# A change to a kernel

A Trainium2 kernel in raw Bass. Each change is traced through the code before it is run; then its result is given, and at the end why.

## The inputs

From the reference program:

~~~python
D_MODEL = 1024
BATCH = 1
SEQ = 512
DEPTH = 1
CHUNK = 64
Q_BLOCK = 128
EPS = 1e-6
DN_HEADS = 8
DN_DK = 128
DN_DV = 128
DN_CONV = 4
MLA_HEADS = 8
MLA_NOPE = 128
MLA_ROPE = 64
MLA_DV = 128
MLA_KV_RANK = 256
ROPE_THETA = 10000.0
D_FF = 2816
FFN_CONV = 3
DN_QK = DN_HEADS * DN_DK
DN_V = DN_HEADS * DN_DV
MLA_QD = MLA_HEADS * (MLA_NOPE + MLA_ROPE)
MLA_VD = MLA_HEADS * MLA_DV
IN_SPLITS = (DN_QK, DN_QK, DN_V, DN_V, DN_HEADS, DN_HEADS, MLA_QD, MLA_KV_RANK, MLA_ROPE, D_MODEL, D_MODEL)
D_IN = DN_QK * 2 + DN_V * 2 + DN_HEADS * 2 + MLA_QD + MLA_KV_RANK + MLA_ROPE + 2 * D_MODEL
PLE_DIM = 256
BRANCH_WIDTH = D_MODEL // 2
N_BRANCH = 4
SG_BLOCK = 128
SG_GROUPS = 4
SG_WIDTH = BRANCH_WIDTH
GLA_HEADS = 4
GLA_DK = 64
GLA_DV = BRANCH_WIDTH // GLA_HEADS
GLA_RANK = 16
GLA_TAU = 16.0
ATT_HEADS = 8
ATT_HD = BRANCH_WIDTH // ATT_HEADS
ATT_BAND = 9
MAX_REL = 256
REL_TABLE = CHUNK + MAX_REL
CONV_WIDTH = BRANCH_WIDTH
CONV_K = 31
D_FF_2 = 4 * D_MODEL
def setup_inputs(seed=0):
    out = dict(first_inputs(seed))
    for name, value in second_inputs(seed + 1).items():
        if name != "x":
            out[name + "_2"] = value
    return out
def setup_inputs(seed=0):
    import zlib
    import numpy as np
    out = dict(_drawn_inputs(seed))
    spreads = {}
    factors = {'norm1_w': 8.0,
     'dn_norm_w': 8.0,
     'mla_kv_norm_w': 8.0,
     'mla_w_uk': 3.143,
     'mla_q_norm_w': 8.0,
     'mla_k_norm_w': 8.0,
     'norm2_w': 7.398,
     'ffn_conv_b': 26.603,
     'sg_ln_g_2': 35.832,
     'sg_ln_b_2': 64.0,
     'gla_b_a_2': 16.563,
     'gla_norm_g_2': 31.984,
     'conv_dw_b_2': 70.896,
     'conv_ln_g_2': 200.0,
     'conv_ln_b_2': 200.0,
     'b_gate_2': 51.735,
     'norm3_g_2': 200.0,
     'b_ple_gate_2': 200.0,
     'norm1_g_2': 5.079,
     'sg_b_2': 25.296,
     'gla_w_a2_2': 4.927,
     'att_rel_bias_2': 31.533,
     'norm2_g_2': 8.0,
     'p_2': 8.0,
     'w_ple_gate_2': 8.0,
     'w_ple_2': 8.0}
    for name, (base, spread) in spreads.items():
        noise = np.random.default_rng([zlib.crc32(name.encode()), seed]).standard_normal(out[name].shape)
        drawn = base * np.exp(spread * noise) if base else spread * noise
        out[name] = __import__('jax').numpy.asarray(drawn.astype(out[name].dtype))
    for name, factor in factors.items():
        out[name] = (out[name] * factor).astype(out[name].dtype)
    return out
~~~

## The kernel

This version passes the check below. Parts that the changes do not touch are left out, as marked.

~~~python
from contextlib import ExitStack
import numpy as np
import concourse.bass as bass
from concourse import mybir
P = 128
S = 512
NT = 57
F32 = mybir.dt.float32
I32 = mybir.dt.int32
F32R = mybir.dt.float32r
ALU = mybir.AluOpType
ACT = mybir.ActivationFunctionType
AX = mybir.AxisListType.X
EPS = 1e-6
C_ID, C_ONE, C_P, C_HS, C_NA, C_NB, C_AM, C_LV, C_SEL, C_COL = 0, 128, 256, 384, 640, 768, 896, 960, 1728, 2752
NCONST = C_COL + 16
K_EPS, K_QB, K_INV, K_ONE, K_HPI, K_ZERO = 0, 1, 2, 3, 4, 5
# ... lines 18 to 46 left out
class Queue:
    def __init__(self, sem):
        self.sem, self.n, self.items, self.seen = sem, 0, [], {}
# ... lines 50 to 54 left out
    def do(self, fn, after=(), sig=True):
# ... lines 56 to 58 left out
        self.items.append(("i", fn, self.sem if sig else None, 1))
        return (self.sem, self.n) if sig else None
    def dma(self, out, in_, ch, after=()):
        self.wait(after)
        ch.n += 16
        self.items.append(("i", lambda e: e.dma_start(out, in_), ch.sem, 16))
        return (ch.sem, ch.n)
# ... lines 66 to 73 left out
class Channel:
    def __init__(self, sem):
        self.sem, self.n = sem, 0
# ... lines 77 to 84 left out
class Ring:
    def __init__(self, bufs):
        self.bufs, self.free, self.at = bufs, [None] * len(bufs), 0
        self.held = [False] * len(bufs)
    def get(self):
        n = len(self.bufs)
        i = next(j % n for j in range(self.at, self.at + n) if not self.held[j % n])
        self.at = i + 1
        self.held[i] = True
        return i, self.bufs[i], self.free[i]
    def put(self, i, tok):
        self.free[i] = tok
        self.held[i] = False
# ... lines 98 to 101 left out
def both(*gens):
    gens = list(gens)
# ... lines 104 to 112 left out
        for _ in g:
            pass
def weave(main, side, n_main, n_side):
    live = [True, True]
    acc = 0.0
    while live[0] or live[1]:
        if live[0]:
            try:
                next(main)
            except StopIteration:
                live[0] = False
        acc += n_side / n_main
        while live[1] and (acc >= 1 or not live[0]):
            acc -= 1
            try:
                next(side)
            except StopIteration:
                live[1] = False
# ... lines 131 to 134 left out
class Weights:
# ... lines 136 to 138 left out
        self.sp, self.ac, self.low_queue = sp, ac, low_queue
        self.loaded, self.parted, self.k = {}, {}, 0
        self.nd = self.ns = 0
    def load(self):
        split, kk, n, parts = self.order[self.nd]
        i, buf, fr = self.raw.get()
# ... lines 145 to 149 left out
    def part(self):
        split, kk, n, parts = self.order[self.ns]
        if split:
            i, buf, v, tok = self.loaded.pop(self.ns)
# ... lines 154 to 164 left out
        for _ in range(min(3, len(self.order or ()))):
            self.load()
        for _ in range(min(2, len(self.order or ()))):
            self.part()
    def get(self, split, kk, n, parts):
        k = self.k
        self.k += 1
        self.seen.append((split, kk, n, parts))
        if self.order is None or len(self.order) <= k:
            self.order = self.seen
        while self.nd <= k:
            self.load()
        while self.ns <= k:
            self.part()
        while self.nd < min(k + 5, len(self.order)) and not all(self.raw.held):
            self.load()
        while self.ns < min(k + 3, self.nd) and not (self.order[self.ns][0] and all(self.high.held)):
            self.part()
        return self.parted.pop(k) if split else self.loaded.pop(k)
def build(nc, D, out, order):
    ctx = ExitStack()
    with ctx:
        def sb(name, shape, dt=F32):
            return ctx.enter_context(nc.sbuf_tensor(name, shape, dt))
        def sem(name):
            return ctx.enter_context(nc.semaphore(name))
        CST = sb("cst", [P, NCONST])
        RAW = sb("wraw", [P, 3, 1024])
# ... lines 193 to 198 left out
        COL = sb("colv", [P, 5, P])
        MOD = sb("mod", [P, 64])
        SM = sb("small", [P, 512])
# ... lines 202 to 208 left out
        A = over("arena", 0, NT, F32)
# ... lines 210 to 217 left out
        pe, ve, ac, po, sp = (Queue(sem(f"s_{n}")) for n in ("pe", "ve", "ac", "po", "sp"))
        nch = [0]
        def channel():
            nch[0] += 1
            return Channel(sem(f"dma{nch[0]}"))
        ident = CST[:, C_ID:C_ID + P]
        ones = CST[:, C_ONE:C_ONE + P]
        def kcol(k, n=P):
            return CST[0:n, C_COL + k:C_COL + k + 1]
        PL = Ring([PS[i] for i in range(3)])
        PA = Ring([PS[i] for i in range(3, 8)])
        SR = Ring([SCR[:, i, :] for i in range(NSC)])
        low_share = [3]
        W = Weights(order, [RAW[:, i, :] for i in range(3)], [channel() for _ in range(3)],
# ... lines 232 to 234 left out
        def mm(o, l, r, start, stop, after=(), sig=False):
            return pe.do(lambda e: e.matmul(o, l, r, start=start, stop=stop), after, sig)
        def tr(o, i, after=(), sig=False, n=P):
            return pe.do(lambda e: e.transpose(o, i, CST[0:n, C_ID:C_ID + n]), after, sig)
        def act(o, i, f, after=(), bias=0.0, scale=1.0, accum=None):
            kw = {} if accum is None else {"accum_out": accum}
            return ac.do(lambda e: e.activation(o, i, f, bias=bias, scale=scale, **kw), after)
        def tt(q, o, a, b, op, after=()):
            return q.do(lambda e: e.tensor_tensor(o, a, b, op), after)
        def ts(q, o, a, s1, s2, op0, op1=None, after=()):
            if op1 is None:
                return q.do(lambda e: e.tensor_scalar(o, a, s1, None, op0), after)
            return q.do(lambda e: e.tensor_scalar(o, a, s1, s2, op0, op1), after)
        def stt(o, a, s, b, op0, op1, after=()):
            return ve.do(lambda e: e.scalar_tensor_tensor(out=o, in0=a, scalar=s, in1=b, op0=op0, op1=op1), after)
        def cp(q, o, i, after=()):
            return q.do(lambda e: e.tensor_copy(o, i), after)
        def ms(q, o, v, after=()):
            return q.do(lambda e: e.memset(o, v), after)
        def now():
            return [(q.sem, q.n) for q in (pe, ve, ac, po)]
# ... lines 256 to 260 left out
        def rows(w, k0, kn, c0, n):
            return w[k0 * P:(k0 + kn) * P, c0:c0 + n].rearrange("(k p) n -> p k n", p=P)
        def mm3(o, wh, wl, xh, xl, start, stop, after=(), sig=False):
# ... lines 264 to 271 left out
        def linear(w, kn, c0, ncol, X, evac, m0=0, r0=0, parts=None, wide=1, fresh=False):
            per = min(256, 1024 // min(kn, 8))
            blocks = list(range(c0, c0 + ncol, per))
            while blocks:
# ... lines 276 to 278 left out
                if fresh:
                    fresh = False
                    got = [W.get(True, kn, per, parts(g) if parts else [(rows(w, r0, kn, g, per), 0)]) for g in batch]
                    banks = [PL.get() for _ in batch]
# ... lines 283 to 289 left out
                for g in batch:
                    n = min(per, c0 + ncol - g)
                    banks = [PL.get() for _ in range(0, n, P)]
                    for k0 in range(0, kn, 8):
                        kk = min(8, kn - k0)
                        src = parts(g) if parts else [(rows(w, r0 + k0, kk, g, n), 0)]
                        j, hv, lv, wt = W.get(True, kk, n, src)
# ... lines 297 to 303 left out
        def linear_tok(w, c0, X, evac):
            banks = [PA.get() for _ in range(4)]
            toks = [None] * 4
            for k0 in range(0, 8, 2):
                j, hv, lv, wt = W.get(True, 2, S, [(rows(w, k0, 2, c0, S), 0)])
# ... lines 309 to 321 left out
        def rinv(srcs, dim, out_, ofree, bias=None, lhs=None):
            bi, bk, fr = PA.get()
            for n, (src, stok) in enumerate(srcs):
                si, sc, sf = SR.get()
                t = act(sc, src, ACT.Square, [stok, sf])
                l = ones if lhs is None or lhs[n] is None else lhs[n]
                t = mm(bk[:, :], l, sc, n == 0, n == len(srcs) - 1, [t, fr if n == 0 else None], sig=True)
                SR.put(si, t)
            t1 = act(out_, bk[:, :], ACT.Ln, [t, ofree], bias=kcol(K_EPS), scale=1.0 / dim)
            PA.put(bi, t1)
            return act(out_, out_, ACT.Exp, t1, scale=-0.5, bias=0.0 if bias is None else bias)
        class Squares:
            def __init__(self, tile, free):
                self.tile, self.tok, self.free = tile, None, free
            def add(self, src, after, q):
                if self.tok is None:
                    self.tok = act(self.tile, src, ACT.Square, [after, self.free])
                    return
                si, sc, sf = SR.get()
                t = act(sc, src, ACT.Square, [after, sf])
                self.tok = tt(q, self.tile, self.tile, sc, ALU.add, [t, self.tok])
                SR.put(si, self.tok)
            def rinv(self, dim, out_, ofree):
                bi, bk, fr = PA.get()
                t = mm(bk[:, :], ones, self.tile, True, True, [self.tok, fr], True)
                t1 = act(out_, bk[:, :], ACT.Ln, [t, ofree], bias=kcol(K_EPS), scale=1.0 / dim)
                PA.put(bi, t1)
                return act(out_, out_, ACT.Exp, t1, scale=-0.5)
        ch0 = channel()
        t_cst = sp.dma(CST[:, :], D["consts"], ch0)
        chc = channel()
        CROW = A[0:8, 55, 0:P]
        t_c = ac.dma(CROW, D["c"].rearrange("z (k p) -> (z k) p", p=P), chc)
# ... lines 355 to 364 stand in the diff
        chr_ = channel()
        ROW = [A[:, 16 + i, 0:P] for i in range(5)]
        colpos = {}
        at = [0, 0]
        t_rz = ms(po, A[:, 16:21, 0:P], 0.0)
        def vec(name, src, n, new=False):
# ... lines 371 to 373 left out
            colpos[name] = (at[0], at[1])
            r = ROW[at[0]][at[1]:at[1] + n, :]
            at[1] += n
            return ac.dma(r, src, chr_, t_rz)
# ... lines 378 to 408 left out
        SC = MOD[:, 48:56]
        bi, bk, fr = PA.get()
        t = tr(bk[:, 0:8], CROW, [t_c, t_cst], True, n=8)
        t_sc = act(SC, bk[:, 0:8], ACT.Silu, t)
# ... lines 413 to 417 left out
        for k in range(8):
# ... lines 419 to 423 left out
            sq.add(XT[k], x_tok[k], po if k % 2 else ve)
        t_x0free = t
        chs1 = channel()
        t_spill = ac.dma(D["xs1"].rearrange("k p n -> p k n"), A[:, 8:16, :], chs1, x_tok)
        t_cols = []
        bi, bk, fr = PA.get()
        for i in range(4):
            t = tr(bk[:, i * P:(i + 1) * P], ROW[i], [t_rows, t_cst, t_rz, fr], True)
        t_cols.append(cp(ve, COL[:, 0:4, :], bk[:, :].rearrange("p (a n) -> p a n", a=4), t))
        PA.put(bi, t_cols[-1])
        bi, bk, fr = PA.get()
        t = tr(bk[:, 0:P], ROW[4], [fr], True)
        t_cols.append(cp(ve, COL[:, 4, :], bk[:, 0:P], t))
        PA.put(bi, t_cols[-1])
        t_rowfree = t
        def col(name, j=0, n=P):
            g, r = colpos[name]
            return COL[0:n, g, r + j:r + j + 1]
# ... lines 442 to 457 stand in the diff
            g0, r0 = colpos["b_ada"]
            t = tt(ve, o, bk[:, 0:8], COL[:, g0, r0 + part * 8:r0 + part * 8 + 8], ALU.add, [t, t_cols])
            PA.put(bi, t)
            if part in (1, 4):
                nm = "n1" if part == 1 else "n2"
                t = stt(o, o, 1.0, cols(nm, 8), ALU.add, ALU.mult, t)
            mod_tok[part] = t
        def modcol(part, k):
# ... lines 466 to 480 stand in the diff
            for k in range(len(src)):
                s2, sc, sf2 = SR.get()
                t = valf(k, sc, src[k], ri, [t_r, stok[k], sf2])
                SR.put(s2, split(pr, k, sc, [t, free], ve if k % 2 else po))
            SR.put(si, t)
        def modulated(shift, scale):
            def f(k, sc, src, ri, after):
                t = tt(po if k % 2 else ve, sc, src, ri, ALU.mult, after)
                return act(sc, sc, ACT.Identity, [t, mod_tok[shift], mod_tok[scale]], bias=modcol(shift, k),
                           scale=modcol(scale, k))
            return f
        def gained(name):
            def f(k, sc, src, ri, after):
                return stt(sc, src, col(name, k), ri, ALU.mult, ALU.mult, after)
            return f
        normed(XT, x_tok, sq, 1024, modulated(0, 1), HP, None)
        t_xfree = [(ve.sem, ve.n), t_spill, t_rowfree, t_x0free, t_adafree]
        w_in = D["w_in"][0]
        QB, KB, VB = 0, 8, 16
        qkv_tok = [None] * 24
        def dn_evac(c):
            def f(m, bk, t):
                dst = A[:, c, :]
                si, sc, sf = SR.get()
                t0 = act(sc, bk[:, :], ACT.Copy, [t, sf, t_cols], scale=col("dnc", 3 * 24 + c))
                for j in (2, 1, 0):
                    s = 3 - j
                    t0 = stt(sc[:, s:S], bk[:, 0:S - s], col("dnc", j * 24 + c), sc[:, s:S], ALU.mult, ALU.add, t0)
                qkv_tok[c] = act(dst, sc, ACT.Silu, [t0, t_xfree])
                SR.put(si, qkv_tok[c])
                return t0
            return f
        def qkv(*more):
            for h in range(8):
                for b in range(3):
# ... lines 516 to 522 stand in the diff
        t_alog = po.dma(SM[0:8, 0:1], D["dn_a_log"].rearrange("z (h o) -> (z h) o", o=1), chd)
        t_alog = po.dma(SM[0:8, 1:2], D["dn_dt_bias"].rearrange("z (h o) -> (z h) o", o=1), chd)
        t_ea = act(SM[0:8, 2:3], SM[0:8, 0:1], ACT.Exp, t_alog)
        t_ea = ts(ve, SM[0:8, 2:3], SM[0:8, 2:3], -1.0, None, ALU.mult, after=t_ea)
        t_rm = ms(po, RM, 1.0, t_adafree)
        t_rm = ms(po, RM.rearrange("p (n c) -> p n c", c=64)[:, :, 0:1], 0.0, t_rm)
        ab_tok = [None, None]
        def ab_evac(m, bk, t):
# ... lines 531 to 533 left out
            ab_tok[0] = act(TMPA, bk[0:8, :], ACT.Identity, [t, t_alog], bias=SM[0:8, 1:2])
            return ab_tok[0]
        run(linear(w_in, 8, 0, 256, HP, ab_evac, fresh=True, parts=lambda g: (
            [(rows(w_in, 0, 8, 4096, 32), 0), (rows(w_in, 0, 8, 4104, 96), 32)] if g == 0 else
            [(rows(w_in, 0, 8, 0, P), 0)])))
        t_bt = ab_tok[1]
        def softplus(dst, x, tmp, xt):
            t1 = stt(tmp, x, -1.0, x, ALU.mult, ALU.min, xt)
            t1 = act(tmp, tmp, ACT.Exp, t1)
            t1 = act(tmp, tmp, ACT.Ln, t1, bias=kcol(K_ONE, tmp.shape[0]))
            return stt(dst, x, 0.0, tmp, ALU.max, ALU.add, t1)
        def scan(o, d0, d1, after):
            return ve.do(lambda e: e.tensor_tensor_scan(o, d0, d1, 0.0, ALU.mult, ALU.add), after)
        t = softplus(TMPA, TMPA, TMPB, ab_tok[0])
        t = ts(ve, TMPA, TMPA, SM[0:8, 2:3], None, ALU.mult, after=[t, t_ea])
# ... lines 549 to 554 stand in the diff
        for j, (src, tk) in enumerate(((BT, t_bt), (GC, t_gc), (DG, t_dg))):
            for b in range(4):
                t = tr(bk[:, (j * 4 + b) * 8:(j * 4 + b) * 8 + 8], src[:, b * P:(b + 1) * P], [tk, fr], True, n=8)
        t_tb = cp(ve, SM[:, 64:128], bk[:, 0:64], t)
        t_te0 = act(TE, bk[:, 32:64], ACT.Exp, t_tb)
        t_td = act(TD, bk[:, 64:96], ACT.Exp, t)
        PA.put(bi, t_td)
# ... lines 562 to 569 left out
        def prep(h, w):
            EG, Dm, Am, Xm, Xt, Bm = (A[:, 36 + 6 * w + i, :] for i in range(6))
            q, k, v = A[:, QB + h, :], A[:, KB + h, :], A[:, VB + h, :]
# ... lines 573 to 575 left out
            s1 = act(EG, q, ACT.Square, [qkv_tok[h], fr0])
            s2 = act(Dm, k, ACT.Square, [qkv_tok[8 + h], fr0])
# ... lines 578 to 607 left out
            for r in range(2):
                rs = slice(64 * r, 64 * r + 64)
# ... lines 610 to 683 left out
        def prep_pairs():
            for h in range(0, 8, 2):
                yield from both(prep(h, 0), prep(h + 1, 1))
        ON = [A[:, 42 + h, :] for h in range(8)]
        QR = [A[:, 50 + j, :] for j in range(4)]
# ... lines 689 to 694 left out
        qn_tok, qr_tok, ck_tok, kr_tok = [None] * 8, [None] * 4, [None] * 2, [None]
        def ck_evac(m, bk, t):
            ck_tok[m] = act(CKV[m], bk[:, :], ACT.Copy, t)
            return ck_tok[m]
        def kr_evac(m, bk, t):
            kr_tok[0] = act(KR, bk[:, :], ACT.Copy, [t, t_xfree])
            return kr_tok[0]
        def rope_evac(j):
            def f(m, bk, t):
                qr_tok[j] = act(QR[j], bk[:, :], ACT.Copy, [t, t_xfree])
                return qr_tok[j]
            return f
        def small_proj():
            for j in range(4):
                yield from linear(w_in, 8, 0, P, HP, rope_evac(j),
                                  parts=lambda g: [(rows(w_in, 0, 8, MQ + (2 * j + e) * 192 + 128, 64), 64 * e)
                                                   for e in range(2)])
# ... lines 712 to 722 stand in the diff
        O3 = A[:, QB:QB + 8, :]
        o_tok = []
        rec_end = []
        def recur():
            s_tok = [t_s0] * 8
            vn_free = [t_s0, t_s0]
            for n in range(8):
                pr, r = n // 2, n % 2
                rs = slice(64 * r, 64 * r + 64)
                vt = []
                for g in range(2):
# ... lines 734 to 738 left out
                    u = A[rs, VB + 4 * g:VB + 4 * g + 4, pr * P:(pr + 1) * P]
                    vt.append(tt(ve, VN[r][rs, 4 * g:4 * g + 4, :], u, b4(bk[:, :])[rs], ALU.subtract,
# ... lines 741 to 743 left out
                ob, obk, ofr = PA.get()
                for h in range(8):
                    c = slice(h * 64, h * 64 + 64)
# ... lines 747 to 777 left out
        KN = [A[:, 16 + j, :] for j in range(2)]
# ... lines 779 to 782 left out
        PR = Ring([A[:, 24 + i, :] for i in range(2)])
        PT = Ring([A[:, 26 + i, :] for i in range(3)])
# ... lines 785 to 796 left out
        for cc in (c1, c2, c3):
            t = stt(CS, SN, -cc, CS, ALU.mult, ALU.add, t)
        t = ts(ve, CS, CS, float(np.float32(3.1415925)), float(np.float32(-3.1415925)), ALU.min, ALU.max, after=t)
        t_sn = act(SN, CS, ACT.Sin, t)
        si, sc, sf = SR.get()
        t = ts(ve, sc, CS, -1.0, None, ALU.mult, after=[t, sf])
        t = tt(ve, CS, CS, sc, ALU.max, [t, t_sn])
        SR.put(si, t)
        t_cs = act(CS, CS, ACT.Sin, t, scale=-1.0, bias=kcol(K_HPI))
        t_rope = [t_cs, t_sn]
        def rope(x, xt):
            bi, bk, fr = PA.get()
            t = mm(bk[:, :], CST[:, C_P:C_P + P], x, True, True, [xt, fr], True)
            si, sc, sf = SR.get()
            t1 = tt(ve, sc, bk[:, :], SN, ALU.mult, [t, sf, t_rope])
            PA.put(bi, t1)
            t2 = tt(po, x, x, CS, ALU.mult, [t, t_rope])
            t3 = tt(po, x, x, sc, ALU.add, [t1, t2])
            SR.put(si, t3)
            return t3
        def hs(e):
# ... lines 818 to 823 stand in the diff
            for j in range(2):
                ck_tok[j] = stt(CKV[j], CKV[j], col("kv", j), ri, ALU.mult, ALU.mult, [t_r, ck_tok[j]])
            SR.put(si, ck_tok[1])
            yield
            for n in range(2):
                i, buf, v, wt = W.get(False, 2, S, [(rows(D["mla_w_uv"][0], 0, 2, n * S, S), 0)])
                for b in range(4):
                    bi, bk, fr = PA.get()
                    for k in range(2):
                        t = mm(bk[:, :], CKV[k][:, b * P:(b + 1) * P], v[:, k, :], k == 0, k == 1,
                               [wt, fr, ck_tok[k]], sig=(k == 1))
                    v_tok.append(cp(ve, V3[:, b, n * S:(n + 1) * S], bk[:, :], [t, rec_end]))
                    PA.put(bi, v_tok[-1])
                W.raw.put(i, t)
                yield
            t_kq = act(KQ, KR, ACT.Square, [kr_tok[0], rec_end])
            t = ts(ve, KR, KR, col("kr"), None, ALU.mult, after=[t_kq, t_cols])
# ... lines 841 to 864 stand in the diff
            t = ts(ve, mx[:, 1:2], mx[:, 0:1], -scale, None, ALU.mult, after=t)
            pi, pr, pf = PR.get()
            t_e = act(pr[:, 0:L], src, ACT.Exp, [t, pf, free], bias=mx[:, 1:2], scale=scale, accum=mx[:, 2:3])
            done(t_e)
            return mi, mx, pi, pr, t_e
        def turned(state, L, free):
            mi, mx, pi, pr, t_e = state
            t = ve.do(lambda e: e.reciprocal(mx[:, 3:4], mx[:, 2:3]), t_e)
            t = ts(ve, pr[:, 0:L], pr[:, 0:L], mx[:, 3:4], None, ALU.mult, after=t)
            MX.put(mi, t)
            bi, bk, fr = PA.get()
            for j in range(L // P):
                tp = tr(bk[:, j * P:(j + 1) * P], pr[:, j * P:(j + 1) * P], [t, fr], True)
            PR.put(pi, tp)
            ti, pt, tf = PT.get()
# ... lines 880 to 886 stand in the diff
            e = h % 2
            rs = slice(64 * e, 64 * e + 64)
            wi, buf, v, wt = W.get(False, 2, P, [(rows(D["mla_w_uk"][0], 0, 2, h * P, P), 0)])
            bi, bk, fr = PA.get()
            for k in range(2):
                t = mm(bk[:, :], v[:, k, :], CKV[k], k == 0, k == 1, [wt, fr, ck_tok[k]], sig=(k == 1))
            W.raw.put(wi, t)
            si, ri, sf = SR.get()
            s2, sc, sf2 = SR.get()
            b2, bk2, fr2 = PA.get()
            t1 = act(sc, bk[:, :], ACT.Square, [t, sf2])
            mm(bk2[:, :], ones, sc, True, False, [t1, fr2])
            t1 = mm(bk2[:, :], hs(0), KQ, False, True, [kq["q"]], True)
            SR.put(s2, t1)
            t_r = act(ri, bk2[:, :], ACT.Ln, [t1, sf], bias=kcol(K_EPS), scale=1.0 / 192)
            PA.put(b2, t_r)
            t_r = act(ri, ri, ACT.Exp, t_r, scale=-0.5)
            t_kn = stt(KN[e], bk[:, :], col("kn"), ri, ALU.mult, ALU.mult, [t_r, t, kn_free[e], rec_end])
            PA.put(bi, t_kn)
            t_kz = tt(ve, KZ[e][rs], KR[rs], ri[rs], ALU.mult, [t_r, kq["r"], kz_free[e], kq["z"]])
# ... lines 907 to 922 stand in the diff
                           [t_p, ofr, v_tok], sig=(j == i))
                PT.put(ti, t)
            kz_free[e] = kn_free[e] = t_s
            ob_tok[h] = act(ON[h], obk[:, :], ACT.Copy, [t, t_s])
            PA.put(ob, ob_tok[h])
            yield
        def mla_heads():
            for h in range(0, 8, 2):
# ... lines 931 to 944 stand in the diff
            o = A[:, QB + m, :]
            on_tok[m] = stt(o, o, col("dn"), sc, ALU.mult, ALU.mult, [on_tok[m], tz])
            SR.put(si, on_tok[m])
            return tz
        MIX = [A[:, 30 + i, :] for i in range(8)]
        GM = [A[:, i, :] for i in (38, 39, 40, 41, 29, 23, 21, 22)]
        mix_tok, gm_tok = [None] * 8, [None] * 8
        def ga_evac(m, bk, t):
            mix_tok[m] = act(MIX[m], bk[:, :], ACT.Sigmoid, [t, rec_end])
            return mix_tok[m]
        def gb_evac(m, bk, t):
            gm_tok[m] = act(GM[m], bk[:, :], ACT.Sigmoid, [t, rec_end, t_rope, kq["r"], qr_tok])
# ... lines 957 to 960 left out
        def split_o():
            h_read = (pe.sem, pe.n)
            for k in range(8):
                split(HP, k, A[:, QB + k, :], [on_tok[k], h_read], po if k % 2 else ve)
                yield
        norms_done = []
# ... lines 967 to 973 stand in the diff
            yield from linear(w_in, 8, GD, 1024, HP, ga_evac, wide=2)
            assert norms_done
# ... lines 976 to 982 stand in the diff
            split(OBP, k, ON[k], [ob_tok[k], att_end, HP.tok], po if k % 2 else ve)
        XR = [A[:, 42 + i, :] for i in range(8)]
        chr1 = channel()
        t = ac.dma(A[:, 42:50, :], D["xs1"].rearrange("k p n -> p k n"), chr1, [t_spill, OBP.tok])
        x_tok = [t] * 8
        def yb_evac(m, bk, t):
            t1 = tt(ve, GM[m], bk[:, :], GM[m], ALU.mult, [t, gm_tok[m]])
            t2 = tt(po, MIX[m], MIX[m], GM[m], ALU.add, [t1, mix_tok[m]])
            mix_tok[m] = split(HP, m, MIX[m], [t2, ya_read], po if m % 2 else ve)
            return t1
        ya_read = (pe.sem, pe.n)
        run(linear(D["w_out_mla"][0], 8, 0, 1024, OBP, yb_evac, fresh=True))
        def res_evac(part, sq_):
            def f(m, bk, t):
                x_tok[m] = stt(XR[m], bk[:, :], modcol(part, m), XR[m], ALU.mult, ALU.add, [t, mod_tok[part], x_tok[m]])
                sq_.add(XR[m], x_tok[m], po)
# ... lines 999 to 1005 left out
        def ffn1():
            held = {}
# ... lines 1008 to 1035 left out
        y_tok = [[None] * 4 for _ in range(4)]
        MG = [A[:, i, :] for i in range(8)]
        mg_tok = [None] * 8
        YDP = pair("yd", [(17, 4)], [(21, 4)])
# ... lines 1040 to 1042 left out
        YD = [A[:, 13 + i, :] for i in range(4)]
# ... lines 1044 to 1058 left out
        def conv():
# ... lines 1060 to 1076 left out
            si, ri, sf = SR.get()
            t_r = rinv([(YD[m], y_tok[3][m]) for m in range(4)], 512, ri, sf)
# ... lines 1079 to 1098 left out
        def sv_norm(b):
            v, t0 = A[:, 25 + b, :], sv_tok[b]
            st = SM[:, 300 + 16 * b:316 + 16 * b]
# ... lines 1102 to 1132 left out
        def merge(n, Y, first):
            for g in range(4):
                sg = {}
                def gate(m, bk, t):
                    si, sc, sf = SR.get()
                    sg[m] = (si, sc, act(sc, bk[:, :], ACT.Sigmoid, [t, sf], bias=col("bg", n * 8 + m)))
                    return sg[m][2]
                def br(m, bk, t):
                    si, sc, tk = sg[m]
                    if first:
                        mg_tok[m] = tt(ve, MG[m], bk[:, :], sc, ALU.mult, [t, tk, end3])
                        SR.put(si, mg_tok[m])
                        return mg_tok[m]
                    t1 = tt(ve, sc, bk[:, :], sc, ALU.mult, [t, tk])
                    mg_tok[m] = tt(po, MG[m], MG[m], sc, ALU.add, [t1, mg_tok[m]])
                    SR.put(si, mg_tok[m])
                    return t1
                yield from linear(D["w_gate_2"][0, n], 8, g * 256, 256, HP, gate, m0=2 * g)
                yield from linear(D["w_branch_2"][0, n], 4, g * 256, 256, Y, br, m0=2 * g)
        weave(chain(conv_proj(), linear_tok(w2, SV, HP, sv_evac), sv_norms(),
                    linear(w2, 8, SU, 512, HP, su_evac), spatial(), merge(0, YAP, True)), conv(), 1, 1)
        end4 = now()
        EXT = A[0:8, 36:38, :].rearrange("p a n -> p (a n)")
# ... lines 1156 to 1159 left out
        t_ext = ac.dma(D["ext"], EXT[:, 0:704], che, t)
        AQT = [A[:, 46 + i, :] for i in range(4)]
        AKZ = [A[:, i, :] for i in (8, 9, 10, 11, 12, 25, 26, 27)]
        VZ = A[:, 28:34, :].rearrange("p a n -> p (a n)").rearrange("p (b j c) -> p b j c", b=4, j=4)
        t_z = [ms(po, A[:, 8:13, :], 0.0, end4), ms(po, A[:, 25:28, :], 0.0, end4)]
        t_vz = ms(po, VZ[:, :, :, 64:128], 0.0, end4)
        aq_tok, ak_tok, av_tok = [None] * 4, [None] * 4, [None] * 4
# ... lines 1167 to 1186 left out
        def gq_evac(m, bk, t):
            gq_tok[m] = act(GQT[m], bk[:, :], ACT.Copy, [t, end4], scale=0.125)
            return gq_tok[m]
        def gk_evac(m, bk, t):
            gk_tok[m] = act(GKT[m], bk[:, :], ACT.Copy, [t, end4])
            return gk_tok[m]
        def gv_evac(b, bk, t):
            gv_tok[b] = act(GVT[b], bk[:, :], ACT.Copy, [t, end4])
            return gv_tok[b]
        def gr_evac(m, bk, t):
            y_tok[1][m] = act(YB[m], bk[:, :], ACT.Silu, [t, end4])
            return y_tok[1][m]
        def gav_evac(m, bk, t):
            ga_tok[0] = act(ALR, bk[0:16, :], ACT.Copy, [t, end4])
            return ga_tok[0]
        run(linear_tok(w2, AV, HP, av_evac))
# ... lines 1203 to 1211 stand in the diff
            i, buf, fr = WB.get()
            src = bass.AP(D["ext"].tensor, D["ext"].offset + 704 * h, [[1, P], [1, S]])
            return i, buf, ac.dma(buf, src, chw[i], [t_ext, fr, end4])
        def rev(buf, hi, n):
# ... lines 1216 to 1255 stand in the diff
            split(YCP, k, AQT[k], [y_tok[2][k], end5], po if k % 2 else ve)
        KDZ = [A[:, 8 + 2 * r:10 + 2 * r, :].rearrange("p a (b d) -> p a b d", b=4) for r in range(2)]
        GS = A[:, 12, :].rearrange("p (h d) -> p h d", h=4)
        RM2 = A[:, 13, :]
        O2 = A[:, 25:29, :]
        cha = channel()
        WA2 = SM[0:16, 0:256]
        t_wa2 = ac.dma(WA2, D["gla_w_a2_2"][0], cha, end5)
        DEC = SM[:, 400:416].rearrange("p (c n) -> p c n", c=2)
        def gla():
            t_z = ms(po, A[:, 8:13, :], 0.0, end5)
# ... lines 1267 to 1269 left out
            for c in range(2):
# ... lines 1271 to 1274 left out
                t = ts(ve, z, bk[:, :], col("glab", c), -1.0, ALU.add, ALU.mult, after=[t, sf])
# ... lines 1276 to 1278 left out
                t = ts(ve, z, z, -1.0 / 16.0, None, ALU.mult, after=t)
# ... lines 1280 to 1291 left out
                for r in range(2):
                    rs = slice(64 * r, 64 * r + 64)
# ... lines 1294 to 1300 left out
            for n in range(8):
# ... lines 1302 to 1306 left out
                for h in range(4):
                    c, e = h // 2, h % 2
                    rs = slice(64 * e, 64 * e + 64)
# ... lines 1310 to 1343 left out
        g_read = (pe.sem, pe.n)
# ... lines 1345 to 1370 left out
        def down(p):
            yield from linear(D["w_ff2_2"][0], 8, 0, 1024, F2[p % 3], add_evac(sq3 if p == 3 else None), r0=8 * p)
            f_read[p % 3] = (pe.sem, pe.n)
# ... lines 1374 to 1377 left out
        t_p = ac.dma(P0, D["p_2"].rearrange("y z (b p) d -> p (y z b) d", p=P), chq, end7)
# ... lines 1379 to 1406 left out
        si, ri, sf = SR.get()
        t_r = sq4.rinv(1024, ri, sf)
# ... lines 1409 to 1425 left out
        sp.wait([t_out, t_spill, t_ext])
# ... lines 1427 to 1430 left out
        def _(eng):
            sp.play(eng)
        @block.gpsimd
        def _(eng):
            po.play(eng)
        @block.scalar
        def _(eng):
            ac.play(eng)
        @block.vector
        def _(eng):
            ve.play(eng)
        @block.tensor
        def _(eng):
# ... lines 1444 to 1450 left out
def kernel(**inputs):
# ... lines 1452 to 1461 left out
    args["ext"] = nc.dram_tensor("ext_dram", (8, 704), F32).ap()
# ... lines 1463 to 1469 left out
~~~

## The check

Each version is built for the chip and then run in the instruction-level simulator with its race detector on. The run must end, and the outputs must be finite and agree with the reference within bounds. A version can fail by a data race, a semaphore race, a deadlock, NaN or inf, wrong values, a read of memory that it has not written, or a refusal by the build. The simulator fills memory that was never written with NaN and refuses most reads of bytes that still belong to an earlier tile. The race detector takes semaphore waits and drains, with what follows from them, as order. Queue order serves between TensorE's matmuls and transposes, except in the row-tile case below; on another engine it does not order a compute instruction's write after an earlier compute instruction's read, whatever the distance. It also counts as data races, when nothing orders them, two engines on one PSUM bank and 32-partition quadrant, reads included; two matmuls from different row tiles of one tiling mode into one bank and quadrant; and two Pool instructions in which different Q7 cores both read or both write the same 16 partitions, the cores being counted from each operand's start partition. A wait on an engine's compute instruction covers its earlier compute instructions. Most reads of SBUF or PSUM bytes last written under another tensor's name are refused, padding included.

## Change 1, to the kernel above

~~~diff
--- before.py
+++ after.py
@@ -355,10 +355,8 @@
         ADA0 = [A[:, 21 + 16 * i:37 + 16 * i, :].rearrange("p (k a) n -> p k (a n)", k=8) for i in range(2)]
         ada_in = []
         for i in range(2):
-            cha0 = channel()
-            for k0 in (0, 4):
-                t = sp.dma(ADA0[i][:, k0:k0 + 4, :], rows(D["w_ada"][0], k0, 4, i * 1024, 1024), cha0)
-            ada_in.append(t)
+            ada_in.append([sp.dma(ADA0[i][:, k0:k0 + 4, :], rows(D["w_ada"][0], k0, 4, i * 1024, 1024), channel())
+                           for k0 in (0, 4)])
         X0 = A[:, 0:8, :].rearrange("p (b a) n -> p b (a n)", b=4)
         chx = channel()
         t_x = ac.dma(X0, D["x"].rearrange("z (b p) d -> p (z b) d", p=P), chx)
@@ -442,16 +440,29 @@
         def cols(name, n):
             g, r = colpos[name]
             return COL[:, g, r:r + n]
+        def chain(*gens):
+            for g in gens:
+                yield from g
+        ACC = A[:, 53:55, :].rearrange("p a n -> p (a n)")
+        acc_free = [None]
+        def ada_add(k, w_, after, acc_tok):
+            if k == 0:
+                return ts(ve, ACC, w_, SC[:, 0:1], None, ALU.mult, after=[after, t_sc, acc_free[0]])
+            return stt(ACC, w_, SC[:, k:k + 1], ACC, ALU.mult, ALU.add, [after, acc_tok])
+        def ada_sum(part, t_acc):
+            bi, bk, fr = PA.get()
+            for c in range(8):
+                t = mm(bk[:, c:c + 1], ACC[:, c * P:(c + 1) * P], ones[:, 0:1], True, True, [t_acc, fr], sig=(c == 7))
+            acc_free[0] = t
+            ada_end(part, bi, bk, t)
         def ada(part):
-            bi, bk, fr = PA.get()
-            for c in range(8):
-                i, buf, v, wt = W.get(False, 8, P, [(rows(D["w_ada"][0], 0, 8, part * 1024 + c * P, P), 0)])
-                for k in range(8):
-                    t = mm(bk[:, c:c + 1], v[:, k, :], SC[:, k:k + 1], k == 0, k == 7, [wt, fr, t_sc], sig=(k == 7))
+            t = None
+            for k in range(8):
+                i, buf, v, wt = W.get(False, 1, 1024, [(rows(D["w_ada"][0], k, 1, part * 1024, 1024), 0)])
+                t = ada_add(k, v[:, 0, :], wt, t)
                 W.raw.put(i, t)
-                if c % 2 == 1 and c < 7:
-                    yield
-            ada_end(part, bi, bk, t)
+                yield
+            ada_sum(part, t)
             yield
         def ada_end(part, bi, bk, t):
             o = MOD[:, part * 8:part * 8 + 8]
@@ -466,15 +477,13 @@
             return MOD[:, part * 8 + k:part * 8 + k + 1]
         W.prime()
         def ada_first(part):
-            bi, bk, fr = PA.get()
-            for c in range(8):
-                for k in range(8):
-                    t = mm(bk[:, c:c + 1], ADA0[part][:, k, c * P:(c + 1) * P], SC[:, k:k + 1], k == 0, k == 7,
-                           [ada_in[part], fr, t_sc], sig=(k == 7))
-            ada_end(part, bi, bk, t)
+            t = None
+            for k in range(8):
+                t = ada_add(k, ADA0[part][:, k, :], ada_in[part][k // 4], t)
+            ada_sum(part, t)
+            return t
         ada_first(0)
-        ada_first(1)
-        t_adafree = (pe.sem, pe.n)
+        t_adafree = ada_first(1)
         def normed(src, stok, sq_, dim, valf, pr, free):
             si, ri, sf = SR.get()
             t_r = sq_.rinv(dim, ri, sf)
@@ -516,7 +525,7 @@
                     c = 8 * b + h
                     if c:
                         yield from linear(w_in, 8, c * P, P, HP, dn_evac(c))
-                    if more and h >= 2:
+                    for _ in range(2 if more and h >= 2 else 0):
                         next(more[0], None)
         GC, BT, DG, RM, TMPA, TMPB = (A[0:8, i, :] for i in (48, 49, 36, 37, 38, 39))
         chd = channel()
@@ -549,6 +558,10 @@
         t_gc = scan(GC, RM, TMPA, [t, t_rm])
         t_dg = tt(ve, DG.rearrange("p (n c) -> p n c", c=64), spread(GC[:, 63:512:64], 2, 64),
                   GC.rearrange("p (n c) -> p n c", c=64), ALU.subtract, t_gc)
+        more = chain(*(ada(p_) for p_ in (2, 3, 4, 5)))
+        first = qkv(more)
+        for _ in range(5):
+            next(first)
         TB, TG, TE, TD = (SM[:, 64 + 32 * i:96 + 32 * i] for i in range(4))
         EGL = SM[:, 192:256].rearrange("p (h n) -> p h n", h=8)
         bi, bk, fr = PA.get()
@@ -712,11 +725,7 @@
             yield from linear(w_in, 8, MC, 256, HP, ck_evac)
             yield from linear(w_in, 8, 0, P, HP, kr_evac,
                               parts=lambda g: [(rows(w_in, 0, 8, MR, 64), 64 * e) for e in range(2)])
-        def chain(*gens):
-            for g in gens:
-                yield from g
-        more = chain(*(ada(p_) for p_ in (2, 3, 4, 5)))
-        weave(chain(qkv(more), small_proj(), more), prep_pairs(), 31, 100)
+        weave(chain(first, more, small_proj()), prep_pairs(), 31, 100)
         ST = A[:, 36:38, :].rearrange("p a (h d) -> p (a h) d", d=P)
         VN = [A[:, 38 + 2 * r:40 + 2 * r, :].rearrange("p a (h d) -> p (a h) d", d=P) for r in range(2)]
         t_s0 = ms(po, A[:, 36:42, :], 0.0, [wk_free, prep_all])
@@ -818,6 +827,7 @@
             return CST[:, C_HS + e * P:C_HS + e * P + P]
         v_tok = []
         kq = {}
+        kz_free, kn_free = [None, None], [None, None]
         def mla_norms():
             si, ri, sf = SR.get()
             t_r = rinv([(CKV[j], ck_tok[j]) for j in range(2)], 256, ri, sf)
@@ -841,24 +851,33 @@
             kq["q"], kq["r"] = t_kq, rope(KR, t)
             kq["z"] = ms(po, A[:, 18:20, :], 0.0, rec_end)
             yield
+            SQ = [KN[0], KN[1], A[:, 26, :]]
+            t = rec_end
             for j in range(4):
-                tr_ = []
+                st = [act(SQ[n], x, ACT.Square, [xt, t]) for n, (x, xt) in enumerate(
+                    ((ON[2 * j], qn_tok[2 * j]), (ON[2 * j + 1], qn_tok[2 * j + 1]), (QR[j], qr_tok[j])))]
+                yield
+                banks = [PA.get() for _ in range(2)]
+                rt = []
+                for e, (bi, bk, fr) in enumerate(banks):
+                    mm(bk[:, :], ones, SQ[e], True, False, [st, fr])
+                    tm = mm(bk[:, :], hs(e), SQ[2], False, True, (), True)
+                    t_r = act(SQ[e], bk[:, :], ACT.Ln, tm, bias=kcol(K_EPS), scale=1.0 / 192)
+                    PA.put(bi, t_r)
+                    rt.append(act(SQ[e], SQ[e], ACT.Exp, t_r, scale=-0.5))
+                PT.free[0] = tm
+                g, r = colpos["qr"]
                 for e in range(2):
                     h = 2 * j + e
-                    si, ri, sf = SR.get()
-                    t_r = rinv([(ON[h], qn_tok[h]), (QR[j], qr_tok[j])], 192, ri, sf, lhs=[None, hs(e)])
-                    qn_tok[h] = stt(ON[h], ON[h], col("qn"), ri, ALU.mult, ALU.mult, [t_r, qn_tok[h], t_cols])
-                    tr_.append((si, ri, t_r))
-                squared = (ac.sem, ac.n)
-                for e in range(2):
-                    si, ri, t_r = tr_[e]
                     rs = slice(64 * e, 64 * e + 64)
-                    g, r = colpos["qr"]
-                    t = stt(QR[j][rs], QR[j][rs], COL[rs, g, r:r + 1], ri[rs], ALU.mult, ALU.mult,
-                            [t_r, squared, qr_tok[j]])
-                    SR.put(si, t)
-                qr_tok[j] = rope(QR[j], t)
-                yield
+                    qn_tok[h] = stt(ON[h], ON[h], col("qn"), SQ[e], ALU.mult, ALU.mult, [rt[e], qn_tok[h], t_cols])
+                    rt.append(stt(QR[j][rs], QR[j][rs], COL[rs, g, r:r + 1], SQ[e][rs], ALU.mult, ALU.mult,
+                                  [rt[e], qr_tok[j]]))
+                t = [qn_tok[2 * j], qn_tok[2 * j + 1], rt]
+                yield
+                qr_tok[j] = rope(QR[j], rt)
+            kn_free[0] = kn_free[1] = t
+            yield
         def probs(src, L, scale, after, done, free):
             mi, mx, mf = MX.get()
             t = ve.do(lambda e: e.tensor_reduce(mx[:, 0:1], src, AX, ALU.max), [after, mf, free])
@@ -880,7 +899,6 @@
             t = act(pt[:, 0:L], bk[:, 0:L], ACT.Copy, [tp, tf, free])
             PA.put(bi, t)
             return ti, pt, t
-        kz_free, kn_free = [None, None], [None, None]
         MS = 192.0 ** -0.5
         ob_tok = [None] * 8
         def mla_head(h):
@@ -907,16 +925,24 @@
             SR.put(si, t_kz)
             yield
             ob, obk, ofr = PA.get()
-            for i in range(4):
+            def scores(i):
                 L = (i + 1) * P
                 s = slice(i * P, L)
                 bi, bk, fr = PA.get()
                 mm(bk[:, 0:L], ON[h][:, s], KN[e][:, 0:L], True, False, [fr, t_kn, qn_tok[h]])
                 mm(bk[:, 0:L], QR[h // 2][:, s], KZ[e][:, 0:L], False, False, [t_kz, qr_tok[h // 2]])
-                t_s = mm(bk[:, s], CST[:, C_NA:C_NA + P], CST[:, C_NB:C_NB + P], False, True, (), True)
-                st = probs(bk[:, 0:L], L, MS, t_s, lambda x: PA.put(bi, x), rec_end)
-                yield
+                t = mm(bk[:, s], CST[:, C_NA:C_NA + P], CST[:, C_NB:C_NB + P], False, True, (), True)
+                return t, probs(bk[:, 0:L], L, MS, t, lambda x: PA.put(bi, x), rec_end)
+            t_s, st = scores(0)
+            yield
+            for i in range(4):
+                L = (i + 1) * P
+                s = slice(i * P, L)
+                if i < 3:
+                    t_s, ahead = scores(i + 1)
+                    yield
                 ti, pt, t_p = turned(st, L, rec_end)
+                st = ahead
                 yield
                 for j in range(i + 1):
                     t = mm(obk[:, s], V3[:, j, h * P:(h + 1) * P], pt[:, j * P:(j + 1) * P], j == 0, j == i,
@@ -931,14 +957,21 @@
                 yield from both(mla_head(h), mla_head(h + 1))
         on_tok = [None] * 8
         def o_norms():
-            for h in range(8):
-                o = A[:, QB + h, :]
-                si, ri, sf = SR.get()
-                t_r = rinv([(o, o_tok[-1])], 128, ri, sf)
-                on_tok[h] = tt(ve if h % 2 else po, o, o, ri, ALU.mult, [t_r, o_tok])
-                SR.put(si, on_tok[h])
-                if h % 2:
-                    yield
+            for g in range(0, 8, 2):
+                got = []
+                for h in (g, g + 1):
+                    si, ri, sf = SR.get()
+                    got.append((si, ri, act(ri, A[:, QB + h, :], ACT.Square, [o_tok, sf])))
+                yield
+                for h, (si, ri, t) in zip((g, g + 1), got):
+                    o = A[:, QB + h, :]
+                    bi, bk, fr = PA.get()
+                    t = mm(bk[:, :], ones, ri, True, True, [t, fr], True)
+                    t = act(ri, bk[:, :], ACT.Ln, t, bias=kcol(K_EPS), scale=1.0 / 128)
+                    PA.put(bi, t)
+                    t = act(ri, ri, ACT.Exp, t, scale=-0.5)
+                    on_tok[h] = tt(ve if h % 2 else po, o, o, ri, ALU.mult, [t, o_tok])
+                    SR.put(si, on_tok[h])
         def z_evac(m, bk, t):
             si, sc, sf = SR.get()
             tz = act(sc, bk[:, :], ACT.Silu, [t, sf])
@@ -967,7 +1000,13 @@
         def norms_then():
             yield from mla_norms()
             norms_done.append(1)
+            lent = [SR.get() for _ in range(2)]
+            PR.bufs += [x[1] for x in lent]
+            PR.free += [x[2] for x in lent]
+            PR.held += [False] * 2
             yield from mla_heads()
+            for n, x in enumerate(lent):
+                SR.put(x[0], PR.free[2 + n])
         def beside():
             yield from o_norms()
             yield from linear(w_in, 8, 3072, 1024, HP, z_evac, wide=2)
@@ -976,7 +1015,7 @@
             yield from linear(w_in, 8, GD + 1024, 1024, HP, gb_evac, wide=2)
             yield from split_o()
             yield from linear(D["w_out_dn"][0], 8, 0, 1024, HP, ya_evac)
-        weave(norms_then(), beside(), 48, 32)
+        weave(norms_then(), beside(), 64, 32)
         OBP = pair("ob", [(0, 8)], [(8, 8)])
         att_end = now()
         for k in range(8):
@@ -1203,9 +1242,9 @@
         run(linear_tok(w2, GV, HP, gv_evac))
         run(linear(w2, 8, AQ, 512, HP, aq_evac))
         run(linear(w2, 8, AK, 512, HP, ak_evac))
-        PR = Ring([A[:, 36 + i, :] for i in range(2)])
+        PR = Ring([A[:, i, :] for i in (36, 37, 55, 56)])
         PT = Ring([A[:, 13 + i, :] for i in range(4)])
-        PR.free = [t_ext, t_ext]
+        PR.free = [t_ext, t_ext, end4, end4]
         WB = Ring([A[:, 34 + i, :] for i in range(2)])
         chw = [channel(), channel()]
         def bias_load(h):
@@ -1216,40 +1255,55 @@
             b = buf[:, hi:hi + 1]
             return bass.AP(b.tensor, b.offset, [list(b.ap[0]), [-1, n]])
         def att_pairs():
-            for j in range(4):
-                wb = [bias_load(2 * j), bias_load(2 * j + 1)]
-                ob, obk, ofr = PA.get()
-                for i in range(4):
-                    L = (i + 1) * P
-                    s = slice(i * P, L)
-                    st = []
-                    for e in range(2):
-                        h = 2 * j + e
-                        bi, bk, fr = PA.get()
-                        mm(bk[:, 0:L], AQT[j][:, s], AKZ[h][:, 0:L], True, False, [fr, aq_tok[j], ak_tok[j], t_z])
-                        t_s = mm(bk[:, s], CST[:, C_NA:C_NA + P], CST[:, C_NB:C_NB + P], False, True, (), True)
-                        si, sc, sf = SR.get()
-                        t = stt(sc[:, 0:L], bk[:, 0:L], 0.125, rev(wb[e][1], L - 1, L), ALU.mult, ALU.add,
-                                [t_s, sf, wb[e][2]])
-                        PA.put(bi, t)
-                        if i == 3:
-                            WB.put(wb[e][0], t)
-                        st.append(probs(sc[:, 0:L], L, 1.0, t, lambda x: SR.put(si, x), end4))
+            wb = {}
+            def scores(j, i):
+                L = (i + 1) * P
+                s = slice(i * P, L)
+                if i == 0:
+                    wb[j] = [bias_load(2 * j), bias_load(2 * j + 1)]
+                st = []
+                for e in range(2):
+                    h = 2 * j + e
+                    bi, bk, fr = PA.get()
+                    mm(bk[:, 0:L], AQT[j][:, s], AKZ[h][:, 0:L], True, False, [fr, aq_tok[j], ak_tok[j], t_z])
+                    t_s = mm(bk[:, s], CST[:, C_NA:C_NA + P], CST[:, C_NB:C_NB + P], False, True, (), True)
+                    si, sc, sf = SR.get()
+                    t = stt(sc[:, 0:L], bk[:, 0:L], 0.125, rev(wb[j][e][1], L - 1, L), ALU.mult, ALU.add,
+                            [t_s, sf, wb[j][e][2]])
+                    PA.put(bi, t)
+                    if i == 3:
+                        WB.put(wb[j][e][0], t)
+                    st.append(probs(sc[:, 0:L], L, 1.0, t, lambda x: SR.put(si, x), end4))
+                return st, t_s
+            todo = [(j, i) for j in range(4) for i in range(4)]
+            st, t_s = scores(0, 0)
+            read = [None] * 4
+            yield
+            for n, (j, i) in enumerate(todo):
+                L = (i + 1) * P
+                s = slice(i * P, L)
+                if n + 1 < len(todo):
+                    ahead, t_s = scores(*todo[n + 1])
+                    read[todo[n + 1][0]] = t_s
                     yield
-                    pts = [turned(st[e], L, end4) for e in range(2)]
-                    yield
-                    for e in range(2):
-                        ti, pt, t_p = pts[e]
-                        for b in range(i + 1):
-                            t = mm(obk[:, s], VZ[:, b, j, 64 * e:64 * e + P], pt[:, b * P:(b + 1) * P],
-                                   e == 0 and b == 0, e == 1 and b == i, [t_p, ofr, av_tok[b], t_vz], sig=(b == i))
-                        PT.put(ti, t)
-                y_tok[2][j] = act(AQT[j], obk[:, :], ACT.Copy, t)
-                PA.put(ob, y_tok[2][j])
-                yield
+                pts = [turned(st[e], L, end4) for e in range(2)]
+                st = ahead
+                yield
+                if i == 0:
+                    ob, obk, ofr = PA.get()
+                for e in range(2):
+                    ti, pt, t_p = pts[e]
+                    for b in range(i + 1):
+                        t = mm(obk[:, s], VZ[:, b, j, 64 * e:64 * e + P], pt[:, b * P:(b + 1) * P],
+                               e == 0 and b == 0, e == 1 and b == i, [t_p, ofr, av_tok[b], t_vz], sig=(b == i))
+                    PT.put(ti, t)
+                if i == 3:
+                    y_tok[2][j] = act(AQT[j], obk[:, :], ACT.Copy, [t, read[j]])
+                    PA.put(ob, y_tok[2][j])
+            yield
         weave(att_pairs(), chain(linear(w2, 8, GA, P, HP, gav_evac), linear(w2, 8, GK, 256, HP, gk_evac),
                                  linear(w2, 8, GQ, 256, HP, gq_evac), linear(w2, 8, GR, 512, HP, gr_evac),
-                                 merge(3, YDP, False)), 36, 21)
+                                 merge(3, YDP, False)), 32, 21)
         end5 = now()
         YCP = pair("yc", [(29, 4)], [(33, 4)])
         for k in range(4):
~~~

### Trace

1. The hunks in order.
 - `ada_in`: four channels, one per half of `ADA0[i]`.
 - `ACC = A[:, 53:55, :]`; `ada_add` accumulates on Vector, `ada_sum` issues eight one-column matmuls into one PA bank; `ada` now fetches [128, 1024] rows through `W`.
 - `ada_first` uses the same helpers; `t_adafree` becomes a Vector token.
 - `qkv` advances `more` twice per block; `first` is advanced five times early; the weave order becomes `first, more, small_proj`.
 - `mla_norms` uses `SQ = [KN[0], KN[1], A[:, 26, :]]` as scratch; `kz_free, kn_free` move up.
 - `mla_head` computes scores one block ahead; `o_norms` is split by a yield; two SR buffers are lent to `PR`; the weave counts change.
 - Attention: `PR` has four buffers (36, 37, 55, 56), with scores one step ahead across pairs.

2. The `ada` shapes. `ADA0[i]` spans 16 slots, so `p (k a) n` with k=8 gives a=2 and rows of 1024. Both halves land before use: k=0..3 waits `ada_in[part][0]`, k=4..7 waits index 1. In `ada`, kk=1 and n=1024 fill the 1024-wide raw buffer. `ACC` is [128, 1024], and `SC[:, k:k+1]` is a per-partition scalar, legal for the Vector engine. The sum over k, then over partitions through `ones`, equals the old product. Does the start flag of column c+1 damage column c? The Trainium skill's PSUM page says `first_mm` clears bits, not data, and each column is complete after its one matmul. Closed.

3. `ACC` reuse. k=0 waits `acc_free[0]`, the last matmul of the previous sum. k=1..7 wait `acc_tok`. The matmuls wait `t_acc`. `W.raw.put(i, t)` hands back the Vector token that read the buffer, so the next load follows the read.

4. Who else owns slots 53 and 54? `ADA0` ends at 52, `CROW` is 55, `ROW` is 16 to 20. `QR[3]` is 53. `rope_evac` writes it after `t`, a projection matmul. `more` is exhausted before `small_proj`, so that PE token lies after the last `ada_sum`, whose matmuls are the last readers of `ACC`. The same holds for `ck_evac` if `CKV` lies in 54. The squares tile `sq` is placed in omitted lines; slot 56 fits, since `KR` waits `t_xfree` while `CKV` does not, but this is not printed.

5. `t_adafree` moved from PE to Vector. Does any write into 21..52 depend on the old PE order? `ab_evac` writes `TMPA` (slot 38) on ScalarE with only `[t, t_alog]`. Earlier on that queue `modulated` waited `mod_tok[0]` and `mod_tok[1]`, and `mod_tok[1]` follows `ada_sum(1)`, which waits the last `ada_add`. So ScalarE has already passed the last read. `RM` waits `t_adafree`; `dn_evac` waits `t_xfree`, which contains it. Closed by the `mod_tok` wait.

6. Counting `more`. `ada` yields 9 times, four parts give 36. `qkv` takes 2 for h=2..7 and b=0..2, which is 36; the remaining `more` in the chain ends the generator. The early `first` steps stay at h below 2 if each linear yields at least once. They write slots 8, 16, 1, 9, 17, disjoint from GC/BT/DG at 48, 49, 36. `chain` is now defined earlier than its first use.

7. `mla_norms`, j=0. The Squares wait `rec_end`, freeing 16, 17, 26. Bank e receives `ones` with `SQ[e]`, then `hs(e)` with `SQ[2]`, sig on the second. `Ln` overwrites `SQ[e]` after `tm`; `Exp` follows by token. The stt into `ON[h]` and `QR[j][rs]` waits `rt[e]`, a later ScalarE instruction than all three Squares, so those reads are past. Indices: `rt` holds two Exp tokens before any stt is appended, so `rt[1]` is right for e=1.

8. j=1 overwrites `SQ`. It waits `t`, holding both `qn_tok` and all of `rt`; Vector reads are covered, and PE's read of `SQ[2]` precedes the `Ln` on ScalarE. `rope(QR[j], rt)` waits both halves. At j=3, `kn_free` receives the same list for the KN writes, and `PT.free[0] = tm` guards slot 26. Nested lists rest on `Queue.wait`, which is omitted; nested lists such as `[t, rec_end]` already occur.

9. `mla_head`. Order: scores(0), scores(1), turned(0), scores(2), turned(1), scores(3), turned(2), turned(3). A head holds two PR entries at most, two heads four; PR has two plus two lent. Is the last `t_s` the final read of KN and KZ? At i=2 it becomes scores(3), and i=3 leaves it. `ON[h]` is overwritten after `[t, t_s]`. PA: two `ob` banks held, one more at a time for scores or turning, of five. The MX ring also needs four live entries; its size is omitted.

10. The loan. `PR.free += [x[2] ...]` keeps the SR tokens, and the return uses `PR.free[2 + n]`, the last transpose that read the buffer. SR demand: two lent plus two in the head start. NSC is omitted. `o_norms` holds two across a yield, but at half a side step per main step it ends around main step 10, while the loan comes after 13 yields; `assert norms_done`, two `linear` calls later in `beside`, is reached around main step 26, so it is also met.

11. `o_norms`: Square into `ri`, matmul waits it, `Ln` writes `ri` after the matmul, Exp, then the multiply of `o` waits Exp, later on ScalarE than the Square that read `o`. `on_tok` is full before `z_evac`.

12. Attention, j=0 to 1. At (0,2), scores(0,3) puts both WB buffers. At (0,3), scores(1,0) calls `bias_load(2)` and `bias_load(3)` with both free, each DMA waiting the stt that read it. `read[0]` is scores(0,3)'s matmul, and the copy into `AQT[0]` waits it. `ob` is taken at i=0 and put at i=3, across one scores call into other banks. PR: two heads by two steps is four. Slots 55 and 56 wait `end4`; the tiles of lines 1167 to 1186 are omitted, and no printed tile of this phase uses them.

13. Weighing. The printed lines show no unordered access or wrong sum. What stays open is omitted, such as ring sizes MX and NSC, `sq`'s slot, other users of 55 and 56. The riskiest new access is the `SQ` scratch in KN and slot 26, closed by `t = [qn_tok[2 * j], qn_tok[2 * j + 1], rt]` and `PT.free[0] = tm`. The forecast is a pass.

Verdict before the run: it passes the check (chance of passing: 77 in 100).

### Result

The version passed the check.

## Why change 1 passed

A near version failed with a data race:

~~~text
RaceCondition: Single-core race (core 0)
READ(arena) without proper synchronization with prior op WRITE(arena) which is DVE instruction #15, but this READ is only synchronized with DVE instructions through #11.
Prior Instruction I-4551 : DVE TensorScalarPtr wait:S[dma6]>=16 out=[dt.float32@arena_set+27136:[[29184, 128], [1, 1024]]] in=[dt.float32@arena_set+10752:[[29184, 128], [1, 1024]], dt.float32@mod_set+48:[[64, 128], [1, 1]]] op0=AluOpType.mult reverse0=False op1=AluOpType.bypass reverse1=False apply_transpose=False is_tensor_scalar_addr=False is_scalar_tensor_tensor=False is_tensor_tensor_scan=False negate_second_output=False  update:S[s_ve]++1
[cut]
~~~

From that version to this one (the hunks that bear on the fault; 3 others are left out):

~~~diff
--- before.py
+++ after.py
@@ -446,8 +446,8 @@
         ACC = A[:, 53:55, :].rearrange("p a n -> p (a n)")
         acc_free = [None]
-        def ada_add(k, w_, after):
+        def ada_add(k, w_, after, acc_tok):
             if k == 0:
                 return ts(ve, ACC, w_, SC[:, 0:1], None, ALU.mult, after=[after, t_sc, acc_free[0]])
-            return stt(ACC, w_, SC[:, k:k + 1], ACC, ALU.mult, ALU.add, after)
+            return stt(ACC, w_, SC[:, k:k + 1], ACC, ALU.mult, ALU.add, [after, acc_tok])
         def ada_sum(part, t_acc):
             bi, bk, fr = PA.get()
@@ -457,7 +457,8 @@
             ada_end(part, bi, bk, t)
         def ada(part):
+            t = None
             for k in range(8):
                 i, buf, v, wt = W.get(False, 1, 1024, [(rows(D["w_ada"][0], k, 1, part * 1024, 1024), 0)])
-                t = ada_add(k, v[:, 0, :], wt)
+                t = ada_add(k, v[:, 0, :], wt, t)
                 W.raw.put(i, t)
                 yield
@@ -477,6 +478,7 @@
         W.prime()
         def ada_first(part):
+            t = None
             for k in range(8):
-                t = ada_add(k, ADA0[part][:, k, :], ada_in[part][k // 4])
+                t = ada_add(k, ADA0[part][:, k, :], ada_in[part][k // 4], t)
             ada_sum(part, t)
             return t
~~~

The easiest place to break is the running sum in `ACC`. Each `stt(ACC, w_, SC[:, k:k + 1], ACC, ...)` reads what the link before it wrote on the same engine, seven times per part (k = 1 to 7). The line that holds it is the wait `[after, acc_tok]`, with `t` passed from one `ada_add` to the next in `ada` and `ada_first`.

In the near version the `stt` of k = 1 to 7 waited only on `after`, the load of the weights. Its message names the k == 0 `TensorScalarPtr`: the output at 27136 is slot 53 (53 × 512), the input at 10752 is slot 21, the first row block of `ADA0[0]`, and the scalar at `mod_set+48` is `SC[:, 0:1]`. That write is DVE instruction #15. The refused read was synchronized only through #11; it is cut off, and is likely the k = 1 `stt` of `ada_first(0)`.

The rule comes from the message, and the Trainium skill's VectorE page agrees: the drain after a Vector instruction does not make a same-engine read-after-write safe; a semaphore wait does.

The three other hunks that differ are not printed here. The message names only the write of `ACC`; how those hunks alone would fare is not run.

On a chip. No chip run of this version is shown, and a pass in the simulator leaves that open.

The trace in hindsight. The forecast was right. Step 3 decided it with "k=1..7 wait `acc_tok`", though without stating the Vector read-after-write rule, and step 13 ranked the `SQ` scratch as riskiest while the near version broke at `ACC`. Step 12 is false in "across one scores call": `ob` taken at (0,0) after `scores(0, 1)` is still held through `scores(0, 2)`, `scores(0, 3)` and `scores(1, 0)`, which is three calls. The pass settles the open doubts on the MX and NSC ring sizes, the slot of `sq`, and slots 55 and 56 for the simulator. Steps 4, 9, 10 and 12 leaned on left-out lines there, as did step 6 on the yields of `linear` and step 10 on `norms_done`.

To carry over. When a sum moves from TensorE accumulation to a chain of Vector instructions on one SBUF tile, check that each link waits on the token of the link before it, not only on its input load.
